# Two-layer recurrent and grouped-attention model forward pass with feed-forward blocks

A Trainium2 kernel in Tile, and a series of changes to it. Each change is traced through the code, then its result is given.

The kernel runs a recurrent block (`layer0`), grouped attention over three groups (`attention`), and two feed-forward blocks (`ffn`). The feed-forward products, printed in `prod` and `mms`, split weights and activations into a high and a low float32r part and accumulate three matmuls per product in PSUM; `up` walks `FLOW`, seven products per pair of weight blocks, and `down` walks three column chunks of 24 spilled activations each. In attention, small closures are queued in `self.quanta` by `window`, `mix` interleaves two lists while keeping each list's own order, and `drain` runs what is left in queue order. Most large tiles share the tag `"s"` of an arena with 38 slots, and Tile derives the waits for tile accesses from the order in which the code reads and writes tiles.

## The inputs

The reference program's inputs, by name, type and shape:

~~~text
x_prompt: float32 [1, 1024, 1024]
x_sample: float32 [8, 1, 1024]
state_lru_h: float32 [1, 8, 1024]
state_conv_a: float32 [1, 8, 3, 1024]
state_ffn_conv: float32 [2, 8, 2, 3072]
cache_k0: float32 [8, 128, 8, 64]
cache_v0: float32 [8, 128, 8, 64]
cache_k1: float32 [8, 512, 8, 64]
cache_v1: float32 [8, 512, 8, 64]
cache_k2: float32 [8, 2048, 8, 64]
cache_v2: float32 [8, 2048, 8, 64]
norm_mix: float32 [2, 1024]
a_w_in: float32 [1, 1024, 2048]
a_conv_w: float32 [1, 4, 1024]
a_conv_b: float32 [1, 1024]
a_gate_a_w: float32 [1, 4, 256, 256]
a_gate_a_b: float32 [1, 1024]
a_gate_x_w: float32 [1, 4, 256, 256]
a_gate_x_b: float32 [1, 1024]
a_lambda: float32 [1, 1024]
a_w_out: float32 [1, 1024, 1024]
kv_norm: float32 [1024]
w_kv: float32 [1024, 3072]
b_w_q: float32 [1, 1024, 1536]
b_w_o: float32 [1, 512, 1024]
norm_ffn: float32 [2, 1024]
ffn_w_up: float32 [2, 1024, 6144]
ffn_conv_w: float32 [2, 3, 3072]
ffn_conv_b: float32 [2, 3072]
ffn_w_down: float32 [2, 3072, 1024]
final_norm: float32 [1024]
~~~

## The kernel

This version passes the check below. Parts that the changes do not touch are left out, as marked.

~~~python
from contextlib import ExitStack, contextmanager
import numpy as np
import concourse.bass as bass
import concourse.bacc as bacc
import concourse.tile as tile
from concourse import mybir
from concourse import bass_utils
F32 = mybir.dt.float32
F32R = mybir.dt.float32r
AF = mybir.ActivationFunctionType
OP = mybir.AluOpType
AX = mybir.AxisListType
T = 1024
NS = 8
NT = T + NS
KD = 8
NF = 24
CH = ((0, 352), (352, 352), (704, 328))
FCH = (CH, ((0, 384), (384, 384), (768, 264)))
HT = NT // 2
HCH = HT // 2
PAIRS = (0, 4, 1, 5, 2, 6, 3, 7)
FORM = {"P1": "A11", "P2": "A12", "P3": "S4", "P4": "A22", "P5": "S1", "P6": "S2", "P7": "S3"}
XFORM = {"P1": "B11", "P2": "B21", "P3": "B22", "P4": "T4", "P5": "T1", "P6": "T2", "P7": "T3"}
ORDER = ("P1", "P6", "P2", "P7", "P5", "P4", "P3")
FLOW = [(0, p) for p in ("P1", "P5", "P2", "P6", "P7")]
FLOW += [(1, "P1"), (1, "P6"), (1, "P2"), (0, "P4"), (0, "P3"), (1, "P7"), (1, "P5"), (1, "P4"), (1, "P3")]
FLOW += [(f, p) for f in range(2, 24) for p in ORDER]
AHEAD = 3
SLOTS = 38
YT = ((0, 3), (3, 6), (6, 8))
WARM = 12
GRP = ((128, 1), (512, 4), (2048, 16))
QKV_ORDER = ((0, 0), (1, 0), (0, 1), (1, 1), (2, 0), (0, 2), (1, 2), (2, 1), (2, 2))
NEG = -1.0e30
COLS = {}
# ... lines 37 to 43 left out
W_IN, W_GATE, W_OUT = 0, 16, 20
W_UP = 28
W_DN = W_UP + 96
W_QKV = W_DN + 48
W_O = W_QKV + 36
NBLK = W_O + 4
# ... lines 50 to 69 left out
class Body:
    def __init__(self, ctx, tc, I, O):
# ... lines 72 to 74 left out
        self.const = ctx.enter_context(tc.tile_pool(name="const", bufs=1))
        self.wp = ctx.enter_context(tc.tile_pool(name="wp", bufs=3))
        self.ar = ctx.enter_context(tc.tile_pool(name="ar", bufs=SLOTS))
        self.dram = ctx.enter_context(tc.tile_pool(name="spill", bufs=1, space=bass.MemoryType.DRAM))
# ... lines 79 to 87 left out
    def p(self, name, a=0, n=None):
        lo, hi = COLS[name]
        n = hi - lo - a if n is None else n
        return self.P1[:, lo + a:lo + a + n]
# ... lines 92 to 106 left out
    def load(self):
# ... lines 108 to 113 left out
        else:
            wr = self.wp.tile([128, 1024], F32, name="wr", tag="wr", bufs=2)
# ... lines 116 to 121 left out
    def prep(self):
# ... lines 123 to 134 left out
        wh, wl = (self.slot(nm, F32R, (128, 1024)) if self.room else
                  self.wp.tile([128, 1024], F32R, name=nm, tag=nm) for nm in ("wh", "wl"))
# ... lines 137 to 139 left out
    def head(self, n):
        i = self.nload
        self.nload = self.nprep = self.ntake = i + 1
        wr = self.wp.tile([128, 1024], F32, name="wr", tag="wr", bufs=2)
        self.nc.sync.dma_start(wr[:, :n], self.I["w"][self.order[i][0]][:, :n])
        self.raw[i] = wr
        wh = self.wp.tile([128, 1024], F32R, name="wh", tag="wh")
        wl = self.wp.tile([128, 1024], F32R, name="wl", tag="wl")
# ... lines 148 to 155 left out
    def take(self):
        i = self.ntake
        while self.nprep <= i:
            self.prep()
        self.ntake += 1
        self.spl.pop(i - 3, None)
        return self.spl[i]
    def pump(self, ahead=2):
        while self.nprep < min(self.ntake + ahead, self.lim):
            self.prep()
        while self.nload < min(self.ntake + ahead + 2 + self.spare, self.lim):
            self.load()
    @contextmanager
    def banks(self, name, units=False):
        with self.tc.tile_pool(name=name, bufs=4 if units else 8, space=bass.MemoryType.PSUM) as p:
            self.psum, self.units, self.half = p, units, None
            yield
    def unit(self):
        return self.psum.tile([128, 2, 512], F32, name="un", tag="un")
    def bank(self):
        if not self.units:
            return self.psum.tile([128, 512], F32, name="bk", tag="bk")
        if self.half is None:
            u = self.unit()
            self.half = u[:, 1]
            return u[:, 0]
        h, self.half = self.half, None
        return h
    def slot(self, nm, dt=F32, shape=(128, NT)):
        return self.ar.tile(list(shape), dt, name=nm, tag="s")
# ... lines 186 to 193 left out
    def drain(self):
        while self.quanta:
            self.quanta.pop(0)()
    def mm(self, ps, cn, w, cols, X, c0, ks, first, last):
        nc = self.nc
        wh, wl = w
# ... lines 200 to 208 left out
    def flush(self):
        while self.defer:
            self.defer.pop(0)()
    def gemm(self, w, cols, X, ks, evac, chunks=CH, defer=False, flush=2):
        new = []
        for ci, (c0, cn) in enumerate(chunks):
# ... lines 215 to 295 left out
    def stream(self, n, h, gain, short):
        nc, k = self.nc, n % 4
        self.hd[n] = self.dram.tile([128, NT], F32, name="hd%d" % n, tag="hd%d" % n)
        nc.sync.dma_start(self.hd[n], h)
        xg = self.XG[n] = self.slot("xg") if short or n == 7 else h
        L = xg[:, :HT]
        T = lambda j: self.TT[k][:, j]
# ... lines 303 to 341 left out
    def rstd_cols(self, c0, cn, ps, accs):
# ... lines 343 to 350 left out
        rc = self.const.tile([128, 24], F32, name="rc", tag="rc", bufs=2)
# ... lines 352 to 363 left out
    def rstd_mid(self, accs=(0,)):
# ... lines 365 to 378 left out
        return [a, b]
    def rstd_chunk(self, ci, bank, piece):
        nc = self.nc
        c0, cn = FCH[1][ci]
# ... lines 383 to 396 left out
    def setup(self):
        nc, I = self.nc, self.I
        self.P1 = self.const.tile([128, NP1], F32, name="P1")
        nc.sync.dma_start(self.P1, I["p1"])
        self.eps = self.const.tile([128, 1], F32, name="eps")
        nc.vector.memset(self.eps, 1e-6)
        self.ones = self.const.tile([128, 128], F32, name="ones")
        nc.vector.memset(self.ones, 1.0)
        self.cst = self.const.tile([128, 384 + 128 + 128 + 32], F32, name="cst")
# ... lines 406 to 409 left out
    def lam(self, pool, c8):
# ... lines 411 to 413 left out
        neg, z, s, s2, acc = [pool.tile([128, 8], F32, name="lam%d" % i) for i in range(5)]
# ... lines 415 to 433 left out
    def layer0(self):
        nc, I, O = self.nc, self.I, self.O
        tc = self.tc
        with tc.tile_pool(name="l0", bufs=1) as pool, self.banks("p0"):
            tmp = self.slot
            def side(nm, dt=F32):
                return pool.tile([128, NT], dt, name=nm, tag="rg", bufs=7)
            P2 = pool.tile([128, 64 + 192], F32, name="P2")
            U = [pool.tile([128, 3 + NT], F32, name="U%d" % i, tag="rg", bufs=7) for i in range(2)]
            for u in U:
                nc.vector.memset(u[:, 0:3], 0.0)
            st_c = pool.tile([128, 8, 11], F32, name="st_c")
            st_h = pool.tile([128, 8, 9], F32, name="st_h")
# ... lines 447 to 462 left out
            X = {}
# ... lines 464 to 484 left out
            preA = pool.tile([128, 8, 8], F32, name="preA")
            tA = pool.tile([128, 8, 8], F32, name="tA")
# ... lines 487 to 493 left out
            XC = {}
            YX = {}
            GT = {}
            Y = {}
# ... lines 498 to 523 left out
                def post():
                    nc.scalar.activation(GT[j], GT[j], AF.Gelu_apprx_tanh)
                    yj = self.slot("y%d" % j)
                    nc.vector.tensor_tensor(yj, HS[j], GT[j], op=OP.mult)
                    Y[j] = yj
                return ev
            HS = {}
            def gates(b, w):
                R, IG = {}, {}
# ... lines 533 to 549 left out
                A, Q = {}, {}
# ... lines 551 to 579 left out
            c8 = self.const.tile([128, 8], F32, name="c8")
# ... lines 581 to 607 left out
            hx = {}
            def fetch(n):
                hx[n] = self.slot("h%d" % n)
                nc.sync.dma_start(hx[n], I["x"][n])
# ... lines 612 to 617 left out
                def post():
                    if n == 7:
                        self.drain()
                    self.stream(n, hx[n], gf, False)
# ... lines 622 to 638 left out
    def open_ffn(self, l):
        self.raw_f = {}
        self.load_f(l, 0)
    def load_f(self, l, f):
        if f >= NF:
            return
        wu = self.wp.tile([128, 1024], F32, name="wr", tag="wr", bufs=2)
        wg = self.slot("wg", F32, (128, 1024)) if f else self.wp.tile([128, 1024], F32, name="wr", tag="wr", bufs=2)
        self.nc.sync.dma_start(wu, self.I["w"][up_idx(l, f, 1)])
        self.nc.sync.dma_start(wg, self.I["w"][up_idx(l, f, 0)])
        self.raw_f[f] = {"A11": wu[:, :512], "A12": wu[:, 512:], "A21": wg[:, :512], "A22": wg[:, 512:]}
    def form(self, i):
        if i >= len(FLOW) or i in self.made:
            return
        nc = self.nc
        f, p = FLOW[i]
        src = self.raw_f[f][FORM[p]]
        t = self.wp.tile([128, 1024], F32R, name="wf", tag=("wh", "wl")[i % 2])
        nc.scalar.activation(t[:, :512], src, AF.Copy)
        nc.vector.tensor_tensor(t[:, 512:], src, t[:, :512].bitcast(F32), op=OP.subtract)
        self.made[i] = t
    def sums(self, f, part, mk):
        if f >= NF:
            return
        r = self.raw_f[f]
        for d, a, b, op in ((("S1", "A21", "A22", OP.add), ("S2", "S1", "A11", OP.subtract)),
                            (("S3", "A11", "A21", OP.subtract), ("S4", "A12", "S2", OP.subtract)))[part]:
            r[d] = mk(d)[:, :512]
            self.nc.gpsimd.tensor_tensor(r[d], r[a], r[b], op=op)
    def first_forms(self):
        self.made = {}
        ss = self.slot("ss", F32, (128, 2, HT))
        return [lambda: self.sums(0, 0, lambda d: ss[:, int(d[1]) - 1])] + [lambda i=i: self.form(i) for i in range(3)]
    def ffn(self, l, last):
        with self.tc.tile_pool(name="ffn%d" % l, bufs=1) as pool:
            with self.banks("pu%d" % l, True):
                later = self.up(l, pool)
            with self.banks("pd%d" % l):
                self.down(l, last, later)
    def up(self, l, pool):
        nc, I, O = self.nc, self.I, self.O
        P3 = pool.tile([128, 2, NF, 8], F32, name="P3")
        nc.sync.dma_start(P3, I["p3"][l])
        U = [pool.tile([128, 3 + NT], F32, name="V%d" % i) for i in range(2)]
        st = pool.tile([128, NF, 10], F32, name="st_f")
        pre = pool.tile([128, NF, 8], F32, name="pre")
        tp = pool.tile([128, NF, 8], F32, name="tp")
        fw = self.p("fw", l * 72, 72).rearrange("p (k f) -> p k f", k=3)
        fb = self.p("fb", l * 24, 24)
        def half(nm):
            return pool.tile([128, HT], F32, name=nm, tag="hs", bufs=9)
        self.halves = half
        self.sums(0, 1, half)
        self.load_f(l, 1)
        for u in U:
            nc.gpsimd.memset(u[:, 0:3], 0.0)
        for s in range(2):
            nc.gpsimd.tensor_tensor(pre if s == 0 else tp, P3[:, s],
                                    fw[:, s].unsqueeze(2).to_broadcast([128, NF, 8]), op=OP.mult)
        nc.gpsimd.tensor_tensor(pre, pre, tp, op=OP.add)
        self.ad = [self.dram.tile([128, NT], F32, name="ad%d" % f, tag="ad%d" % f) for f in range(NF)]
        cup, T1, u2, u3, made, order = {}, {}, {}, {}, self.made, FLOW
        v = nc.vector
        two = lambda t: t.rearrange("p (c n) -> p c n", c=2)
        def prod(i):
            u = self.unit()
            w = made.pop(i)
            B = [self.F[XFORM[order[i][1]], k] for k in range(4)]
            for c in range(2):
                c0 = c * HCH
                for k in range(4):
                    wh, wl = w[:, k * 128:k * 128 + 128], w[:, 512 + k * 128:640 + k * 128]
                    xh, xl = (B[k][:, j, c0:c0 + HCH] for j in range(2))
                    ps = u[:, c, :HCH]
                    nc.tensor.matmul(ps, wh, xh, start=(k == 0), stop=False)
                    nc.tensor.matmul(ps, wh, xl, start=False, stop=False)
                    nc.tensor.matmul(ps, wl, xh, start=False, stop=(k == 3))
            return u[:, :, :HCH]
# ... lines 717 to 723 left out
        def add(o, a, b):
            v.tensor_tensor(two(o), a, two(b), op=OP.add)
        def evac(f, p, ps):
            u = U[f % 2]
            if p == "P1":
                cup[f] = self.slot("cup")
                nc.scalar.activation(two(cup[f][:, :HT]), ps, AF.Copy)
                if f == 0:
                    nc.scalar.activation(two(cup[f][:, HT:]), ps, AF.Copy)
            elif p == "P6":
                u2[f] = half("u2")
                add(u2[f], ps, cup[f][:, HT:] if f == 0 else cup[f][:, :HT])
            elif p == "P2":
                add(cup[f][:, :HT], ps, cup[f][:, :HT])
            elif p == "P7":
                u3[f] = half("u3")
                add(u3[f], ps, u2[f])
            elif p == "P5":
                add(cup[f][:, HT:], ps, u2[f])
                add(u2[f], ps, u3[f])
                v.tensor_tensor(u[:, 3 + HT:], u2.pop(f), self.rs[:, HT:], op=OP.mult)
            elif p == "P4":
                add(u3[f], ps, u3[f])
                v.tensor_tensor(u[:, 3:3 + HT], u3.pop(f), self.rs[:, :HT], op=OP.mult)
                T1[f] = self.slot("t1")
                nc.scalar.activation(T1[f], u[:, 3:3 + NT], AF.Identity, scale=fw[:, 2, f:f + 1], bias=fb[:, f:f + 1])
            elif p == "P3":
                add(cup[f][:, HT:], ps, cup[f][:, HT:])
                t1 = T1[f]
                for d in (1, 2):
                    v.scalar_tensor_tensor(t1[:, :T], u[:, 3 - d:3 - d + T], fw[:, 2 - d, f:f + 1],
                                           t1[:, :T], op0=OP.mult, op1=OP.add)
                v.tensor_tensor(t1[:, T:], t1[:, T:], pre[:, f], op=OP.add)
# ... lines 757 to 763 left out
        for i, (f, p) in enumerate(FLOW):
# ... lines 765 to 774 left out
            self.form(i + AHEAD)
            ps = prod(i)
            if i >= len(FLOW) - 2:
                self.make(i - len(FLOW) + 2)
            if (f, p) == (0, "P5"):
                held = ps
            else:
                evac(f, p, ps)
            if i < 8:
                for _ in range(4 if i < 2 else 3):
                    if late:
                        late.pop(0)()
            if f == 0 and p == "P7":
                ra()
            elif f == 0 and p == "P5":
                self.sums(1, 0, half)
            elif (f, p) == (1, "P1"):
                self.load_f(l, 2)
                self.sums(1, 1, half)
                rb()
                evac(0, "P5", held)
            elif p == "P1" and f:
                gelu(f - 1)
                self.load_f(l, f + 2)
                self.roll()
            elif (f, p) == (1, "P7"):
                gelu(0)
            elif (f, p) == (1, "P4"):
                put(0)
                self.load_f(l, 3)
            if p == "P2" and f > 1:
                put(f - 1)
            if f and p == ("P5" if f == 1 else "P2"):
                self.sums(f + 1, 0, half)
            elif f and p == ("P4" if f == 1 else "P7"):
                self.sums(f + 1, 1, half)
        nc.sync.dma_start(O["ffn_old"][l], P3[:, 1])
        def end():
            put(f)
            nc.sync.dma_start(O["ffn_new"][l], st)
        return [lambda: gelu(f), end]
    def fetch(self, i):
        if i < 3 * NF and i not in self.araw:
            c0, cn = self.fch[i // NF]
            self.araw[i] = self.halves("ac")
            self.nc.sync.dma_start(self.araw[i][:, :cn], self.ad[i % NF][:, c0:c0 + cn])
    def make(self, i):
        if i < 3 * NF and i not in self.chunk:
            nc, cn = self.nc, self.fch[i // NF][1]
            self.fetch(i)
            r, self.araw[i] = self.araw[i], None
            t = self.chunk[i] = self.slot("ax", F32R, (128, 2, 384))
            nc.scalar.activation(t[:, 0, :cn], r[:, :cn], AF.Copy)
            nc.vector.tensor_tensor(t[:, 1, :cn], r[:, :cn], t[:, 0, :cn].bitcast(F32), op=OP.subtract)
    def down(self, l, last, later):
# ... lines 830 to 832 left out
        def mms(ps, cn, w, n, x, first, stop):
            wh, wl = (t[:, n * 128:n * 128 + 128] for t in w)
            xh, xl = (x[:, j, :cn] for j in range(2))
            nc.tensor.matmul(ps, wh, xh, start=first, stop=False)
            nc.tensor.matmul(ps, wh, xl, start=False, stop=False)
            nc.tensor.matmul(ps, wl, xh, start=False, stop=stop)
        if last:
            yt = [self.slot("yt", F32, (128, b - a, FCH[l][2][1])) for a, b in YT]
        else:
            self.X = {n: None for n in range(KD)}
        s0 = self.ssq[0] = self.slot("ssq")
        rsf = self.rs
        if last:
            self.rs, self.room, self.spare = self.slot("rs"), 1, 3
        else:
            self.spare = 2
        dd = {}
        def clear(n, ci, ps):
            c0, cn = FCH[l][ci]
            if n % 2 == 0:
                dd["t"] = self.slot("d", F32, (128, 2, HT))
            dd[n] = dd["t"][:, n % 2, :cn]
            v.tensor_tensor(dd[n], ps, rsf[:, c0:c0 + cn], op=OP.mult)
        def join(n, ci):
            c0, cn = FCH[l][ci]
            s = slice(c0, c0 + cn)
            hs = h[n][:, s]
            v.tensor_tensor(hs, dd[n], hs, op=OP.add)
# ... lines 861 to 872 left out
            if last and ci == 2 and n > 5:
                rest.append(sq)
            elif n:
                (v if last and ci == 2 and n > 4 else nc.gpsimd).tensor_tensor(s0[:, s], s0[:, s], sq, op=OP.add)
            return xl
        def final(ci, n):
            c0, cn = FCH[l][ci]
            hs = h[n][:, c0:c0 + cn]
            v.scalar_tensor_tensor(hs, hs, self.p("gfin", n, 1), self.rs[:, c0:c0 + cn], op0=OP.mult, op1=OP.mult)
            nc.sync.dma_start(O["y"][n][:, c0:c0 + cn], hs)
        rest, todo = [], []
        back = lambda: None
        for ci, (c0, cn) in enumerate(FCH[l]):
            bk = [self.bank() for _ in range(KD)]
            ps = [b[:, :cn] for b in bk]
            late = 0
            if ci and last:
                late = 5
                b7 = bk[7]
                ra, rb = self.rstd_chunk(ci - 1, lambda: b7, lambda j: b7[:, j * 128:j * 128 + 128])
            held = []
            for k in range(NF - 2):
                i = ci * NF + k
                w = self.take()
                self.fetch(i + 4)
                self.pump()
                self.make(i + 1)
                if ci == 0 and 2 <= k < 2 + KD:
                    nc.sync.dma_start(h[k - 2], self.hd[k - 2])
                x = self.chunk.pop(i)
                for n in range(KD - (k < late)):
                    mms(ps[n], cn, w, n, x, k == 0, False)
                if k < late:
                    held.append((w, x))
                    if k == 2:
                        ra()
                    elif k == 3:
                        rb()
                    elif k == late - 1:
                        for j, (w, x) in enumerate(held):
                            mms(ps[7], cn, w, 7, x, j == 0, False)
                        held = []
                if last and ci and 6 <= k < 6 + KD:
                    final(ci - 1, k - 6)
                if ci == 0 and k >= 1 and later:
                    later.pop(0)()
                if todo:
                    todo.pop(0)()
            w = self.take(), self.take()
            i = ci * NF + NF - 2
            for j in range(2, 6):
                self.fetch(i + j)
            self.make(i + 1)
            if i + 2 == len(FCH[l]) * NF:
                self.spare = 0
            self.pump(1)
            self.make(i + 2)
            if i + 2 == len(FCH[l]) * NF and not last:
                self.room = 1
                self.prep()
            x = self.chunk.pop(i), self.chunk.pop(i + 1)
            now = last or ci == 2
            for n in range(KD):
                for j in range(2):
                    mms(ps[n], cn, w[j], n, x[j], False, j == 1)
# ... lines 938 to 944 left out
            if not now:
                def step(n, ci=ci):
                    def g():
                        nonlocal back
                        if n < KD:
                            nxt = join(n, ci)
                        back()
                        back = nxt if n < KD else lambda: None
                    return g
                todo = [step(n) for n in range(KD + 1)]
        self.room = 0
        if last:
            c0, cn = FCH[l][2]
            self.final_tail(c0, cn, yt, [s0[:, c0:c0 + cn]] + rest)
    def final_tail(self, c0, cn, yt, acc):
        nc = self.nc
        ps = self.bank()
        s = slice(c0, c0 + cn)
        for i, a in enumerate(acc):
            nc.tensor.matmul(ps[:, :cn], self.ones, a, start=(i == 0), stop=(i == len(acc) - 1))
        rs = self.rs[:, s]
        nc.scalar.activation(rs, ps[:, :cn], AF.Sqrt, scale=1.0 / 1024, bias=self.eps)
        nc.vector.reciprocal(rs, rs)
        y = self.O["y"]
        for (a, b), v in zip(YT, yt):
            nc.vector.tensor_tensor(v, v, rs.unsqueeze(1).to_broadcast([128, b - a, cn]), op=OP.mult)
            nc.sync.dma_start(bass.AP(tensor=y.tensor, offset=y.offset + a * 128 * NT + c0,
                                      ap=[[NT, 128], [128 * NT, b - a], [1, cn]]), v)
    def attention(self):
        nc, I, O = self.nc, self.I, self.O
        ident, mask = self.ident, self.mask
        X = self.X
        std = lambda k: k * 128
        allk = list(range(KD))
        SW = (1920, 1536, 1024)
        ST = ("S0", "S1", "S0")
        with ExitStack() as ctx:
            pool = ctx.enter_context(self.tc.tile_pool(name="att", bufs=1))
            ctx.enter_context(self.banks("p2"))
            dram = ctx.enter_context(self.tc.tile_pool(name="scr", bufs=2, space=bass.MemoryType.DRAM))
            S, V, QK, oT, OG, W = {}, {}, {}, {}, {}, {}
            mdc = pool.tile([128, 3, 2, 2, 8], F32, name="mdc")
            nM = pool.tile([128, 3, 2, 8], F32, name="nM")
            smp = [pool.tile([128, 3, 4, 8], F32, name="smp%d" % i) for i in range(3)]
            dec_o = pool.tile([128, 4, 8], F32, name="dec_o")
            curz = pool.tile([128, 8, 2], F32, name="curz")
# ... lines 991 to 993 left out
            def ev_qkv(which, hp, g):
                r = GRP[g][1]
                def ev(ps, ci, c0, cn):
                    if ci == 0:
                        QK[which, hp, g] = slot("qkv"[which])
                    t = QK[which, hp, g]
                    pc = min(cn, T - c0)
                    o = t[:, 0:T].rearrange("p (r n) -> p n r", r=r)[:, c0 // r:(c0 + pc) // r, :]
                    nc.vector.tensor_tensor(o, ps[:, :pc].rearrange("p (n r) -> p n r", r=r),
                                            self.rs[:, c0:c0 + pc].rearrange("p (n r) -> p n r", r=r), op=OP.mult)
                    if ci == 2:
                        nc.vector.tensor_tensor(smp[which][:, g, hp], ps[:, pc:cn], self.rs[:, T:], op=OP.mult)
                return ev
            def blocks(g):
                res = []
                for i in range(8):
                    if g == 0:
                        res.append((i, [0] if i == 0 else [i - 1, i], 0 if i == 0 else 128 + 256 * (i - 1)))
                    elif g == 1:
                        r, m = divmod(i, 2)
                        res.append((i, [2 * r] if m == 0 else [2 * r, 2 * r + 1], r * 384 + 128 * m))
                    else:
                        res.append((i, [i], 128 * i))
                return res
            def outs(which, hp, g):
                t = QK[which, hp, g]
                o = O["p%s%d" % ("qkv"[which], g)][hp]
                if g == 0:
                    nc.sync.dma_start(o, t[:, 896:1024])
                elif g == 1:
                    nc.sync.dma_start(o, t[:, 0:T].rearrange("p (r n) -> p r n", r=4)[:, :, 128:])
                else:
                    nc.sync.dma_start(o, t[:, 0:T])
            def q_qk(hp, g):
                out = []
                def score(i, kb, off, h):
                    def f():
                        if i == 0 and h == 0:
                            S[g] = pool.tile([128, 2, SW[g]], F32, name="S%d" % g, tag=ST[g])
                        q, k = QK[0, hp, g], QK[1, hp, g]
                        rows = slice(64 * h, 64 * h + 64)
                        n = 128 * len(kb)
                        ps = self.bank()
                        nc.tensor.matmul(ps[:, :n], q[rows, i * 128:(i + 1) * 128],
                                         k[rows, kb[0] * 128:kb[0] * 128 + n], start=True, stop=True)
                        m0 = 256 if g == 2 else 256 - n
                        nc.vector.tensor_tensor_reduce(S[g][:, h, off:off + n], ps[:, :n], mask[:, m0:m0 + n],
                                                       1.0, -3.0e38, op0=OP.add, op1=OP.max,
                                                       accum_out=mdc[:, g, 0, h, i:i + 1])
                    return f
                def neg(a):
                    def f():
                        nc.vector.tensor_scalar(nM[:, g, :, 4 * a:4 * a + 4], mdc[:, g, 0, :, 4 * a:4 * a + 4],
                                                -0.125, None, op0=OP.mult)
                    return f
                for i, kb, off in blocks(g):
                    out += [score(i, kb, off, h) for h in range(2)]
                    if i % 4 == 3:
                        out.append(neg(i // 4))
                return out + [lambda: outs(1, hp, g)]
            def q_ex(hp, g):
                def f(a, h):
                    def e():
                        for i, kb, off in blocks(g)[4 * a:4 * a + 4]:
                            sl = S[g][:, h, off:off + 128 * len(kb)]
                            nc.scalar.activation(sl, sl, AF.Exp, scale=0.125, bias=nM[:, g, h, i:i + 1],
                                                 accum_out=mdc[:, g, 1, h, i:i + 1])
                    return e
                return [f(a, h) for a in range(2) for h in range(2)]
            def q_rows(hp, g):
                def t():
                    ps = self.bank()
                    nc.tensor.transpose(ps[:32, 0:128], mdc[:, g].rearrange("p m h i -> p (m h i)"), ident)
                    rt = pool.tile([32, 128], F32, name="rt", tag="rt", bufs=1)
                    nc.vector.tensor_copy(rt, ps[:32, 0:128])
                    st["rt"] = rt
                def o():
                    dm[g] = dram.tile([4096], F32, name="dm%d" % g, tag="dm%d" % g)
                    nc.sync.dma_start(dm[g].rearrange("(q c) -> q c", q=32), st["rt"])
                return [t, o]
            def q_weights(hp):
# ... lines 1075 to 1090 left out
                def e1():
                    M = st["M"]
                    E = pool.tile([16, 3, 2, 64], F32, name="E", tag="E")
# ... lines 1094 to 1109 left out
                def o():
                    dw = dram.tile([6144], F32, name="dw", tag="dw")
# ... lines 1112 to 1116 left out
                def f():
                    W[g] = slot("W", F32, (128, T))
                    dw = st["dw"]
                    for h in range(2):
                        nc.sync.dma_start(W[g][64 * h:64 * h + 64],
                                          bass.AP(tensor=dw.tensor, offset=dw.offset + g * 2048 + h * 1024,
                                                  ap=[[0, 64], [1, 1024]]))
                return f
            def q_comb(hp, g):
                def f():
                    if g == 0:
                        oT[hp] = slot("oT%d" % hp)
                        nc.vector.tensor_tensor(oT[hp][:, :T], OG[0], W[0], op=OP.mult)
                        return
                    if hp < 3:
                        nc.gpsimd.tensor_tensor(OG[g], OG[g], W[g], op=OP.mult)
                    elif g == 1:
                        nc.vector.tensor_tensor(OG[g], OG[g], W[g], op=OP.mult)
                    nc.vector.tensor_tensor(oT[hp][:, :T], oT[hp][:, :T], OG[g], op=OP.add)
                return f
            def q_v(hp, g):
                def f(a):
                    def e():
                        if a == 0:
                            V[g] = slot("Vt", F32, (128, 8, 128))
                        v = QK[2, hp, g]
                        ps = self.bank()
                        for j in range(4):
                            b = 4 * a + j
                            nc.tensor.transpose(ps[:, j * 128:(j + 1) * 128], v[:, b * 128:(b + 1) * 128], ident)
                        nc.scalar.activation(V[g][:, 4 * a:4 * a + 4].rearrange("p i d -> p (i d)"), ps, AF.Copy)
                    return e
                return [f(0), f(1), lambda: outs(2, hp, g)]
            def q_pv(hp, g, pre=False):
                tr, pv, both = [], [], []
                bl = blocks(g)
                pts = {}
                def trans(key, h, us):
                    def f():
                        n = 128 * len(us)
                        ps = self.bank()
                        for j, (i, kb, off) in enumerate(us):
                            nc.tensor.transpose(ps[:, j * 128:(j + 1) * 128], S[g][:, h, off:off + 128], ident)
                        if pre:
                            if h == 0:
                                pts["t", key[0]] = slot("k")
                            pt = pts["t", key[0]][:, 512 * h:512 * h + 512]
                        else:
                            if key == (0, 0, 0):
                                st["pt"] = slot("pt", F32, (128, 2, 512))
                            st["n"] = st.get("n", 0) + 1
                            pt = st["pt"][:, st["n"] % 2]
                        nc.scalar.activation(pt[:, :n], ps[:, :n], AF.Copy)
                        pts[key] = pt
                    return f
                def prod(key, a, h, us, fl):
                    def f():
                        if ("ob", a) not in pts:
                            pts["ob", a] = self.bank()
                        ob = pts["ob", a]
                        for j, (i, kb, off) in enumerate(us):
                            c = (i % 4) * 128
                            nc.tensor.matmul(ob[64 * h:64 * h + 64, c:c + 128], V[g][:, kb, 64 * h:64 * h + 64],
                                             pts[key][:, j * 128:(j + 1) * 128], start=fl[j][0], stop=fl[j][1])
                    return f
                def evac(a):
                    def f():
                        ob = pts["ob", a]
                        r = GRP[g][1]
                        if a == 0:
                            OG[g] = slot("og", F32, (128, T))
                        if g == 0:
                            nc.vector.tensor_copy(OG[g][:, a * 512:(a + 1) * 512], ob)
                            return
                        vw = lambda t: t.rearrange("p (n r) -> p r n", r=r)[:, a * r // 2:(a + 1) * r // 2, :]
                        src = ob.rearrange("p (r n) -> p r n", r=r // 2)
                        if pre:
                            nc.vector.tensor_tensor(vw(OG[g]), src, vw(W[g]), op=OP.mult)
                        else:
                            nc.vector.tensor_copy(vw(OG[g]), src)
                    return f
                pend = []
                for a in range(2):
                    for h in range(2):
                        us, fl = [], []
                        for i, kb, off in bl[4 * a:4 * a + 4]:
                            for x, b in enumerate(kb):
                                us.append((i, b, off + 128 * x))
                                fl.append((x == 0, x == len(kb) - 1))
                        for c in range(0, len(us), 4):
                            t = trans((a, h, c), h, us[c:c + 4])
                            m = prod((a, h, c), a, h, us[c:c + 4], fl[c:c + 4])
                            tr.append(t)
                            pv.append(m)
                            both.append(t)
                            both += pend
                            pend = [m]
                    pv.append(evac(a))
                    pend.append(evac(a))
                return (tr, pv) if pre else both + pend
            def q_dec(hp, g):
                def tr():
                    kd = slot("kd", F32, (128, 1024))
                    nc.sync.dma_start(kd, I["kd"][g * 4 + hp])
                    ps = self.bank()
                    nc.tensor.transpose(ps[:8, 0:128], smp[0][:, g, hp], ident)
                    qr = pool.tile([8, 128], F32, name="qr", tag="qr")
                    nc.vector.tensor_copy(qr, ps[:8, 0:128])
# ... lines 1225 to 1228 left out
                def out():
                    dq = dram.tile([1024], F32, name="dq", tag="dq")
# ... lines 1231 to 1239 left out
                def red():
                    sc = pool.tile([128, 16], F32, name="sc", tag="sc")
                    nc.vector.reduce_sum(sc, dec["kd"].rearrange("p (b d) -> p b d", b=16), axis=AX.X)
                    dec["sc"] = sc
                def fin():
# ... lines 1245 to 1248 left out
                    if g == 0:
                        dec["s"] = pool.tile([16, 3, 129], F32, name="sdec", tag="sdec")
                    nc.vector.tensor_copy(dec["s"][:, g], ps[:16, :129])
                return [tr, out, bc, mul, red, fin]
            def q_dsoft(hp):
                def a():
                    pd = dec["s"]
                    dmx = pool.tile([16, 4], F32, name="dmx", tag="dmx")
# ... lines 1257 to 1266 left out
                def b():
# ... lines 1268 to 1271 left out
                    ptd = pool.tile([128, 3, 16], F32, name="ptd", tag="ptd")
                    nc.vector.tensor_copy(ptd.rearrange("p g b -> p (g b)"), ps[:, 0:48])
                    rc = pool.tile([16, 3, 8], F32, name="rcur", tag="rcur")
# ... lines 1275 to 1281 left out
                    def f():
                        vd[g] = slot("vd", F32, (128, 1024))
                        nc.sync.dma_start(vd[g], I["vd"][g * 4 + hp])
                    return f
                def mul(g):
                    def f():
                        v = vd[g].rearrange("p (b h d) -> p b h d", b=NS, h=2)
                        pb = dec["ptd"][:, g].rearrange("p (b h) -> p b h", b=NS)
                        nc.vector.tensor_tensor(v, v, pb.unsqueeze(3).to_broadcast([128, NS, 2, 64]), op=OP.mult)
                    return f
                def add(g):
                    def f():
                        nc.vector.tensor_tensor(vd[0], vd[0], vd[g], op=OP.add)
# ... lines 1295 to 1314 left out
            def q_dcur(hp):
                def e():
# ... lines 1317 to 1319 left out
                    cur = pool.tile([128, 3, 8], F32, name="cur", tag="cur")
# ... lines 1321 to 1324 left out
                return [e]
            def mix(a, b):
                out, n = [], max(len(a), 1)
                k = 0
                for i, f in enumerate(a):
                    out.append(f)
                    while k < len(b) and (k + 1) * n <= (i + 1) * len(b):
                        out.append(b[k])
                        k += 1
                return out + b[k:]
            nop = lambda: None
            def window(jobs, qs, first=False):
                self.quanta = list(qs)
                self.qslots = 24 * len(jobs) - 4
                if first:
                    w0, w1 = self.take(), self.take()
                    ra, rb = self.rstd_mid()
                    self.multi([(w0, std, jobs[0]), (w1, std, jobs[1])], X, allk, {5: [ra], 6: [rb]})
                else:
                    for ev in jobs:
                        w = self.take()
                        self.pump()
                        self.gemm(w, std, X, allk, ev)
                self.drain()
            H, OX = {}, {}
            def recon(k, eng):
                hk = slot("h%d" % k)
                eng.tensor_tensor(hk, X[k][0].bitcast(F32), X[k][1].bitcast(F32), op=OP.add)
                H[k] = hk
# ... lines 1354 to 1358 left out
            def osample(hp):
                xh, xl = OX[hp]
                nc.scalar.activation(xh[:, T:NT], dec_o[:, hp], AF.Copy)
                nc.vector.tensor_tensor(xl[:, T:NT], dec_o[:, hp], xh[:, T:NT].bitcast(F32), op=OP.subtract)
            def ox_in(hp, tag):
                def f():
                    if tag == "q":
                        t = [slot("ox", F32R) for _ in "hl"]
                    else:
                        o = pool.tile([128, 2, NT], F32R, name="ox", tag=tag)
                        t = o[:, 0], o[:, 1]
                    osplit(hp, *t)
                    osample(hp)
                return f
            late = {}
            for hp in range(4):
# ... lines 1375 to 1392 left out
                window([ev_qkv(2, hp, 0)], [nop] + d[:1]
                       + mix(q_qk(hp, 1), [ex[0], d[1], ex[1], nop, nop, d[2], ex[2], nop, ex[3]]))
                window([ev_qkv(0, hp, 2), ev_qkv(1, hp, 2)],
                       q_v(hp, 0) + mix(q_pv(hp, 0), [d[3]] + q_rows(hp, 0) + d[4:] + q_ex(hp, 1)))
                d = q_dec(hp, 2)
                late["d"] = dp = q_dpv(hp)
                late["red"] = dp[5]
                qw = q_weights(hp)
                ds = q_dsoft(hp)
                ex = q_ex(hp, 2)
                qk = q_qk(hp, 2)
                r1, r2 = q_rows(hp, 1), q_rows(hp, 2)
                w5 = [nop] + d[:1] + mix(qk[:9], [d[1], nop, d[2]]) + mix(qk[9:], ex[:2] + r1 + d[3:4]) + ex[2:]
                window([ev_qkv(2, hp, 1)], w5 + dp[:1])
                if hp < 3:
                    window([ev_qkv(2, hp, 2)], q_v(hp, 1) + mix(
                        q_pv(hp, 1), [nop] + r2[:1] + d[4:5] + r2[1:] + d[5:] + [nop] + qw[:1] + ds[:2] + qw[1:2] + ds[2:]
                        + qw[2:3] + dp[1:2] + qw[3:]))
                    continue
                tr2, pv2 = q_pv(hp, 2, True)
                window([ev_qkv(2, hp, 2)], q_v(hp, 1) + mix(
                    q_pv(hp, 1) + tr2,
                    [ox_in(0, "q"), r2[0], d[4], r2[1], d[5], ds[0], qw[0], ds[1], qw[1], ds[2], qw[2], dp[1], dp[2], qw[3],
# ... lines 1416 to 1422 left out
            def last():
                xh, xl = OX[3] = [slot("ox", F32R) for _ in "hl"]
                o = oT[3]
                for c0, c1 in ((0, 352), (352, 704), (704, T)):
                    s = slice(c0, c1)
                    nc.vector.tensor_tensor(o[:, s], o[:, s], OG[2][:, s], op=OP.add)
                    nc.scalar.activation(xh[:, s], o[:, s], AF.Copy)
                for c0, c1 in ((0, 352), (352, 704), (704, T)):
                    s = slice(c0, c1)
                    nc.vector.tensor_tensor(xl[:, s], o[:, s], xh[:, s].bitcast(F32), op=OP.subtract)
                osample(3)
                for n in (2, 6, 3, 7):
                    recon(n, nc.gpsimd)
            self.F, self.TT, self.XG, self.hd, self.lag = {}, {}, {}, {}, lambda: None
            self.h = H
            gf = self.p("gf1")
            def ev_o(n):
                def ev(ps, ci, c0, cn):
                    hs = H[n][:, c0:c0 + cn]
                    nc.vector.tensor_tensor(hs, ps[:, :cn], hs, op=OP.add)
                    return None if ci < 2 else post
                def post():
                    if n == 2:
                        self.open_ffn(1)
                    elif n == 6:
                        ff = self.first_forms()
                        ff[0]()
                        st["ff"] = ff[1:]
                    elif n == 3:
                        self.quanta, self.qslots = [lambda: None] * 2 + st["ff"], 10
                    elif n == 7:
                        self.drain()
                    self.stream(n, H[n], gf, True)
                return ev
            col = lambda j: (lambda k: j * 512 + k * 128)
            for q in range(4):
                w = self.take()
                if q == 0:
                    self.multi([(w, col(j), ev_o(q + 4 * j)) for j in range(2)], OX, [0, 1, 2, 3],
                               {1: dp[5:] + q_v(3, 2) + [q_comb(3, 0), q_bc(3, 2), q_comb(3, 1)], 2: q_dcur(3) + pv2, 3: [last]})
                    continue
                self.pump()
# ... lines 1465 to 1481 left out
def build_inputs(a):
    f = np.float32
    D = {}
# ... lines 1485 to 1536 left out
OUTS = {"y": (8, 128, NT), "lru": (128, 72), "ca_old": (128, 128), "ca_new": (128, 88),
# ... lines 1538 to 1586 left out
def kernel(**inputs):
    a = {k: np.asarray(v) for k, v in inputs.items()}
    D = build_inputs(a)
    nc = bacc.Bacc("TRN2", target_bir_lowering=False, num_devices=1, dynamic_dma_scratch_size=512)
    I = {n: shaped(n, nc.dram_tensor("in_%s_dram" % n, v.shape, mybir.dt.from_np(v.dtype), kind="ExternalInput").ap())
         for n, v in D.items()}
    O = {n: shaped(n, nc.dram_tensor("out_%s_dram" % n, s, F32, kind="ExternalOutput").ap())
# ... lines 1594 to 1602 left out
~~~

## The check

Each version is built for the chip and then run in the instruction-level simulator with its race detector on. The run must end, and the outputs must be finite and agree with the reference within bounds. A version can fail by a data race (a PSUM bank conflict among them), a semaphore race, a deadlock, NaN or inf, wrong values, a read of memory that it has not written, or a refusal by the build. The simulator fills memory that was never written with NaN and refuses most reads of bytes that still belong to an earlier tile. Tile gives a tile its slot at its first write; tiles of one tag take their slots in the order in which the code first writes them, while other ready work may be reordered; a deadlock over slots is found when the kernel is built.

## Change 1, to the kernel above

This one passes the check and is taken as given; a later change starts from it.

~~~diff
--- before.py
+++ after.py
@@ -670,10 +670,9 @@
         ss = self.slot("ss", F32, (128, 2, HT))
         return [lambda: self.sums(0, 0, lambda d: ss[:, int(d[1]) - 1])] + [lambda i=i: self.form(i) for i in range(3)]
     def ffn(self, l, last):
-        with self.tc.tile_pool(name="ffn%d" % l, bufs=1) as pool:
-            with self.banks("pu%d" % l, True):
+        with self.banks("pf%d" % l, True):
+            with self.tc.tile_pool(name="ffn%d" % l, bufs=1) as pool:
                 later = self.up(l, pool)
-            with self.banks("pd%d" % l):
                 self.down(l, last, later)
     def up(self, l, pool):
         nc, I, O = self.nc, self.I, self.O
@@ -687,7 +686,6 @@
         fb = self.p("fb", l * 24, 24)
         def half(nm):
             return pool.tile([128, HT], F32, name=nm, tag="hs", bufs=9)
-        self.halves = half
         self.sums(0, 1, half)
         self.load_f(l, 1)
         for u in U:
@@ -784,15 +782,16 @@
                 for _ in range(4 if i < 2 else 3):
                     if late:
                         late.pop(0)()
-            if f == 0 and p == "P7":
+            if f == 0 and p == "P6":
                 ra()
+            elif f == 0 and p == "P7":
+                rb()
+                evac(0, "P5", held)
             elif f == 0 and p == "P5":
                 self.sums(1, 0, half)
             elif (f, p) == (1, "P1"):
                 self.load_f(l, 2)
                 self.sums(1, 1, half)
-                rb()
-                evac(0, "P5", held)
             elif p == "P1" and f:
                 gelu(f - 1)
                 self.load_f(l, f + 2)
@@ -816,7 +815,7 @@
     def fetch(self, i):
         if i < 3 * NF and i not in self.araw:
             c0, cn = self.fch[i // NF]
-            self.araw[i] = self.halves("ac")
+            self.araw[i] = self.slot("ac", F32, (128, 384))
             self.nc.sync.dma_start(self.araw[i][:, :cn], self.ad[i % NF][:, c0:c0 + cn])
     def make(self, i):
         if i < 3 * NF and i not in self.chunk:
@@ -845,7 +844,7 @@
         if last:
             self.rs, self.room, self.spare = self.slot("rs"), 1, 3
         else:
-            self.spare = 2
+            self.spare = 1
         dd = {}
         def clear(n, ci, ps):
             c0, cn = FCH[l][ci]
@@ -883,19 +882,19 @@
         rest, todo = [], []
         back = lambda: None
         for ci, (c0, cn) in enumerate(FCH[l]):
-            bk = [self.bank() for _ in range(KD)]
-            ps = [b[:, :cn] for b in bk]
+            us = [self.unit() for _ in range(4)]
+            ps = [us[n // 2][:, n % 2, :cn] for n in range(KD)]
             late = 0
             if ci and last:
                 late = 5
-                b7 = bk[7]
+                b7 = us[3][:, 1]
                 ra, rb = self.rstd_chunk(ci - 1, lambda: b7, lambda j: b7[:, j * 128:j * 128 + 128])
             held = []
             for k in range(NF - 2):
                 i = ci * NF + k
                 w = self.take()
-                self.fetch(i + 4)
                 self.pump()
+                self.fetch(i + 3)
                 self.make(i + 1)
                 if ci == 0 and 2 <= k < 2 + KD:
                     nc.sync.dma_start(h[k - 2], self.hd[k - 2])
@@ -927,9 +926,6 @@
                 self.spare = 0
             self.pump(1)
             self.make(i + 2)
-            if i + 2 == len(FCH[l]) * NF and not last:
-                self.room = 1
-                self.prep()
             x = self.chunk.pop(i), self.chunk.pop(i + 1)
             now = last or ci == 2
             for n in range(KD):
@@ -955,6 +951,7 @@
         self.room = 0
         if last:
             c0, cn = FCH[l][2]
+            self.half = None
             self.final_tail(c0, cn, yt, [s0[:, c0:c0 + cn]] + rest)
     def final_tail(self, c0, cn, yt, acc):
         nc = self.nc
@@ -1431,8 +1428,10 @@
                     s = slice(c0, c1)
                     nc.vector.tensor_tensor(xl[:, s], o[:, s], xh[:, s].bitcast(F32), op=OP.subtract)
                 osample(3)
-                for n in (2, 6, 3, 7):
-                    recon(n, nc.gpsimd)
+                recon(2, nc.vector)
+                recon(6, nc.vector)
+                recon(3, nc.gpsimd)
+                recon(7, nc.vector)
             self.F, self.TT, self.XG, self.hd, self.lag = {}, {}, {}, {}, lambda: None
             self.h = H
             gf = self.p("gf1")
@@ -1442,14 +1441,10 @@
                     nc.vector.tensor_tensor(hs, ps[:, :cn], hs, op=OP.add)
                     return None if ci < 2 else post
                 def post():
-                    if n == 2:
+                    if n == 6:
                         self.open_ffn(1)
-                    elif n == 6:
-                        ff = self.first_forms()
-                        ff[0]()
-                        st["ff"] = ff[1:]
                     elif n == 3:
-                        self.quanta, self.qslots = [lambda: None] * 2 + st["ff"], 10
+                        self.quanta, self.qslots = [lambda: None] * 5 + self.first_forms(), 10
                     elif n == 7:
                         self.drain()
                     self.stream(n, H[n], gf, True)
~~~

## Change 2, to the kernel above

~~~diff
--- before.py
+++ after.py
@@ -1024,31 +1024,38 @@
                     nc.sync.dma_start(o, t[:, 0:T].rearrange("p (r n) -> p r n", r=4)[:, :, 128:])
                 else:
                     nc.sync.dma_start(o, t[:, 0:T])
+            nop = lambda: None
             def q_qk(hp, g):
                 out = []
-                def score(i, kb, off, h):
+                def score(us):
                     def f():
-                        if i == 0 and h == 0:
+                        if us[0][0] == 0:
                             S[g] = pool.tile([128, 2, SW[g]], F32, name="S%d" % g, tag=ST[g])
                         q, k = QK[0, hp, g], QK[1, hp, g]
-                        rows = slice(64 * h, 64 * h + 64)
-                        n = 128 * len(kb)
-                        ps = self.bank()
-                        nc.tensor.matmul(ps[:, :n], q[rows, i * 128:(i + 1) * 128],
-                                         k[rows, kb[0] * 128:kb[0] * 128 + n], start=True, stop=True)
-                        m0 = 256 if g == 2 else 256 - n
-                        nc.vector.tensor_tensor_reduce(S[g][:, h, off:off + n], ps[:, :n], mask[:, m0:m0 + n],
-                                                       1.0, -3.0e38, op0=OP.add, op1=OP.max,
-                                                       accum_out=mdc[:, g, 0, h, i:i + 1])
+                        work = []
+                        for i, kb, off in us:
+                            for h in range(2):
+                                rows = slice(64 * h, 64 * h + 64)
+                                n = 128 * len(kb)
+                                ps = self.bank()
+                                nc.tensor.matmul(ps[:, :n], q[rows, i * 128:(i + 1) * 128],
+                                                 k[rows, kb[0] * 128:kb[0] * 128 + n], start=True, stop=True)
+                                work.append((i, off, h, n, ps))
+                        for i, off, h, n, ps in work:
+                            m0 = 256 if g == 2 else 256 - n
+                            nc.vector.tensor_tensor_reduce(S[g][:, h, off:off + n], ps[:, :n], mask[:, m0:m0 + n],
+                                                           1.0, -3.0e38, op0=OP.add, op1=OP.max,
+                                                           accum_out=mdc[:, g, 0, h, i:i + 1])
                     return f
                 def neg(a):
                     def f():
                         nc.vector.tensor_scalar(nM[:, g, :, 4 * a:4 * a + 4], mdc[:, g, 0, :, 4 * a:4 * a + 4],
                                                 -0.125, None, op0=OP.mult)
                     return f
-                for i, kb, off in blocks(g):
-                    out += [score(i, kb, off, h) for h in range(2)]
-                    if i % 4 == 3:
+                bl = blocks(g)
+                for i in range(0, 8, 2):
+                    out += [score(bl[i:i + 2]), nop]
+                    if i % 4 == 2:
                         out.append(neg(i // 4))
                 return out + [lambda: outs(1, hp, g)]
             def q_ex(hp, g):
@@ -1162,22 +1169,22 @@
                                 pts["t", key[0]] = slot("k")
                             pt = pts["t", key[0]][:, 512 * h:512 * h + 512]
                         else:
-                            if key == (0, 0, 0):
+                            if h == 0:
                                 st["pt"] = slot("pt", F32, (128, 2, 512))
-                            st["n"] = st.get("n", 0) + 1
-                            pt = st["pt"][:, st["n"] % 2]
+                            pt = st["pt"][:, h]
                         nc.scalar.activation(pt[:, :n], ps[:, :n], AF.Copy)
                         pts[key] = pt
                     return f
-                def prod(key, a, h, us, fl):
+                def prod(a, c0, us, fl):
                     def f():
                         if ("ob", a) not in pts:
                             pts["ob", a] = self.bank()
                         ob = pts["ob", a]
                         for j, (i, kb, off) in enumerate(us):
                             c = (i % 4) * 128
-                            nc.tensor.matmul(ob[64 * h:64 * h + 64, c:c + 128], V[g][:, kb, 64 * h:64 * h + 64],
-                                             pts[key][:, j * 128:(j + 1) * 128], start=fl[j][0], stop=fl[j][1])
+                            for h in range(2):
+                                nc.tensor.matmul(ob[64 * h:64 * h + 64, c:c + 128], V[g][:, kb, 64 * h:64 * h + 64],
+                                                 pts[a, h, c0][:, j * 128:(j + 1) * 128], start=fl[j][0], stop=fl[j][1])
                     return f
                 def evac(a):
                     def f():
@@ -1197,20 +1204,18 @@
                     return f
                 pend = []
                 for a in range(2):
-                    for h in range(2):
-                        us, fl = [], []
-                        for i, kb, off in bl[4 * a:4 * a + 4]:
-                            for x, b in enumerate(kb):
-                                us.append((i, b, off + 128 * x))
-                                fl.append((x == 0, x == len(kb) - 1))
-                        for c in range(0, len(us), 4):
-                            t = trans((a, h, c), h, us[c:c + 4])
-                            m = prod((a, h, c), a, h, us[c:c + 4], fl[c:c + 4])
-                            tr.append(t)
-                            pv.append(m)
-                            both.append(t)
-                            both += pend
-                            pend = [m]
+                    us, fl = [], []
+                    for i, kb, off in bl[4 * a:4 * a + 4]:
+                        for x, b in enumerate(kb):
+                            us.append((i, b, off + 128 * x))
+                            fl.append((x == 0, x == len(kb) - 1))
+                    for c in range(0, len(us), 4):
+                        t = [trans((a, h, c), h, us[c:c + 4]) for h in range(2)]
+                        m = prod(a, c, us[c:c + 4], fl[c:c + 4])
+                        tr += t
+                        pv.append(m)
+                        both += t + pend
+                        pend = [m]
                     pv.append(evac(a))
                     pend.append(evac(a))
                 return (tr, pv) if pre else both + pend
@@ -1332,7 +1337,6 @@
                         out.append(b[k])
                         k += 1
                 return out + b[k:]
-            nop = lambda: None
             def window(jobs, qs, first=False):
                 self.quanta = list(qs)
                 self.qslots = 24 * len(jobs) - 4
~~~

Scores are issued two blocks at a time for both heads, and each `prod` multiplies both heads from a `pt` tile allocated per group. Two things are to be checked: whether both halves of `pt` keep their group's transposes until the delayed `prod` reads them, and whether the shorter `qk` list, still cut at 9, keeps each `neg` ahead of the `q_ex` that reads `nM`.

The line `both += t + pend` queues a group's two `trans` closures, head 0 and then head 1, ahead of the previous group's `prod`. At `h == 0` each group takes a new `pt` tile, `pt = st["pt"][:, h]` separates the heads, and `pts[key]` keeps the view that `prod` looks up as `pts[a, h, c0]`. For group 0 with `a == 0`, seven units form groups of four and three. The second group's copies go into a second tile, and the first is released only after its `prod` has read it, so both halves keep their data. If the arena has no free slot, the second tile can wait for that release, because the first group's `prod` reads nothing from the second tile. The heads accumulate in rows 0-63 and 64-127 of `ob`; the PSUM page of the Trainium skill states that groups in different quadrants of a bank are independent.

`q_qk` now returns 11 entries, with `neg(0)` at index 4, the scores of blocks 6 and 7 at 7, `neg(1)` at 9 and `outs` at 10. So `qk[:9]` holds every score and `neg(0)`. Mixing two entries with five gives `neg(1)`, `ex[0]`, `ex[1]`, `outs`, `r1`, `d[3]`, and `ex[2:]` follows. Every `q_ex` step of group 2 reads `nM` columns already written.

Verdict: it passes the check.

Result: the version passed the check.

## Change 3, on top of change 2

~~~diff
--- before.py
+++ after.py
@@ -1406,7 +1406,7 @@
                 ex = q_ex(hp, 2)
                 qk = q_qk(hp, 2)
                 r1, r2 = q_rows(hp, 1), q_rows(hp, 2)
-                w5 = [nop] + d[:1] + mix(qk[:9], [d[1], nop, d[2]]) + mix(qk[9:], ex[:2] + r1 + d[3:4]) + ex[2:]
+                w5 = [nop] + d[:1] + mix(qk[:5], [d[1], nop, d[2]]) + mix(qk[5:], ex[:2] + r1 + d[3:4]) + ex[2:]
                 window([ev_qkv(2, hp, 1)], w5 + dp[:1])
                 if hp < 3:
                     window([ev_qkv(2, hp, 2)], q_v(hp, 1) + mix(
~~~

The list `qk` in `w5` is cut after five entries instead of nine, so that more of the group-2 score work is mixed with `ex[:2]`, `r1` and `d[3:4]`. Two things are to be checked: whether `neg(0)` and the scores of blocks 0 to 3 precede `ex[:2]`, and whether `neg(1)` and the scores of blocks 4 to 7 precede `ex[2:]`.

`q_qk` returns 11 entries: scores of blocks 0 and 1, `nop`, scores of blocks 2 and 3, `nop`, `neg(0)`, scores of 4 and 5, `nop`, scores of 6 and 7, `nop`, `neg(1)`, `outs`. The first five therefore end with `neg(0)`, and `mix(qk[:5], [d[1], nop, d[2]])` stands wholly ahead of the second `mix`. `ex[0]` and `ex[1]` read blocks 0 to 3 of `S[2]` and `nM` columns 0 to 3, all written by those five entries.

The second `mix` has six entries in `a` and five in `b`. Its test `(k + 1) * n <= (i + 1) * len(b)` first holds at `i = 1`, as 6 <= 10, and then once at each later `i`. The order is scores 4 and 5, `nop`, `ex[0]`, scores 6 and 7, `ex[1]`, `nop`, the two steps of `r1` around `neg(1)`, `outs`, `d[3]`. Scores 6 and 7 write columns 768 to 1023 of `S[2]`, while `ex[0]` and `ex[1]` rewrite columns 0 to 511. `ex[2:]` is appended after the whole `mix`, so blocks 4 to 7 and `neg(1)` precede it.

Verdict: it passes the check.

Result: the version passed the check.

## Change 4, on top of change 3

~~~diff
--- before.py
+++ after.py
@@ -1169,9 +1169,10 @@
                                 pts["t", key[0]] = slot("k")
                             pt = pts["t", key[0]][:, 512 * h:512 * h + 512]
                         else:
-                            if h == 0:
+                            if key == (0, 0, 0):
                                 st["pt"] = slot("pt", F32, (128, 2, 512))
-                            pt = st["pt"][:, h]
+                            st["n"] = st.get("n", 0) + 1
+                            pt = st["pt"][:, st["n"] % 2]
                         nc.scalar.activation(pt[:, :n], ps[:, :n], AF.Copy)
                         pts[key] = pt
                     return f
~~~

In the non-`pre` path, `pt` becomes one slot per `q_pv` call, its two halves taken in turn through `st["n"]`, instead of a new slot for each group. Two things are to be checked: whether each half of `pt` still holds its own group's transposes when the delayed `prod` reads it, and whether the two heads of one group always get different halves.

A group's `trans` closures come in the order head 0, head 1, and `both += t + pend` places the previous group's `prod` after both. Four `trans` calls therefore run before the first `prod`. `st["n"]` rises by one in each, so with two halves they take p, 1-p, p, 1-p of the single `pt` tile. The second group's head 0 lands on the first group's head 0, and head 1 likewise.

For group 0 with `a == 0` the groups have four and three units. The second group's copies write columns 0 to 383 of both halves. Then `prod(a, c0, us, fl)` for `c0 == 0` reads `pts[a, h, c0]`, views of those same halves. Tile follows the order of the code, so the matmuls wait for the overwriting copies and multiply the first three units' values by weights of the next group. There is no race, only the wrong data.

The heads of one group do get different halves, since their two calls are consecutive `trans` calls and the count advances by one. That leaves the overwrite standing: `OG[g]`, and through it `oT` and the attention output, hold wrong numbers.

Verdict: it gives wrong values.

Result: the version gave wrong values.

~~~text
output 0 (1, 1024, 1024): relative error 6.386e-01 (under 2e-2 is asked for); farthest at (0, 741, 726): 74.2804183959961 for -52.4201545715332
output 1 (8, 1, 1024): relative error 1.091e-05 (under 2e-2 is asked for); farthest at (1, 0, 155): -25.13396644592285 for -25.13177490234375
output 2 (1, 1, 1024): relative error 3.810e-06 (under 2e-2 is asked for); farthest at (0, 0, 177): -5.814019680023193 for -5.814146995544434
output 3 (1, 8, 1024): relative error 2.571e-06 (under 2e-2 is asked for); farthest at (0, 2, 137): 6.694425582885742 for 6.694469928741455
output 4 (1, 1, 3, 1024): relative error 4.194e-07 (under 2e-2 is asked for); farthest at (0, 0, 0, 21): 5.626992702484131 for 5.626979827880859
[cut]
~~~

## Change 5, on top of change 1

~~~diff
--- before.py
+++ after.py
@@ -919,9 +919,9 @@
                     todo.pop(0)()
             w = self.take(), self.take()
             i = ci * NF + NF - 2
-            for j in range(2, 6):
-                self.fetch(i + j)
+            self.fetch(i + 2)
             self.make(i + 1)
+            self.fetch(i + 3)
             if i + 2 == len(FCH[l]) * NF:
                 self.spare = 0
             self.pump(1)
~~~

At the end of each chunk `down` now fetches only `i + 2` before `make(i + 1)` and `i + 3` after it, instead of four chunks ahead of it. Two things are to be checked: whether the `ac` and `ax` tiles get their arena slots without a wait on a later release, and whether every `araw` entry, lookahead gaps included, is loaded before `make` reads it.

Take `ci == 0`, where `i` is 22 at the chunk's end. The loop's `self.fetch(i + 3)` reached 24 at `k == 21`, so the `ac` tiles of 23 and 24 are live and `fetch(24)` returns at once. `make(23)` uses one up, `fetch(25)` adds one, and `make(24)` uses another. The version it starts from holds 23 to 27 here, five tiles. In the next chunk `k == 0` fetches 27 and makes 25; `k == 1` fetches 28 and, inside `make(26)`, 26. That gives three live, the same 26, 27 and 28 that the version it starts from holds there. No `ac` is first written earlier than it was, and every `ax` keeps its place, so at no point of the code are more arena tiles held than in that passing version.

Index 26, like 50 after the second chunk, is a gap in the lookahead. `make` runs `self.fetch(i)` before `r, self.araw[i] = self.araw[i], None`, so its DMA is issued there, and Tile holds the ScalarE copy and VectorE subtraction until the tile is written. Index 2 is fetched earlier, in `up`. In the last chunk 72 and 73 fail `i < 3 * NF`. Every read follows its load.

Verdict: it passes the check.

Result: the version passed the check.

## Change 6, to the kernel above

~~~diff
--- before.py
+++ after.py
@@ -1402,7 +1402,7 @@
                 ex = q_ex(hp, 2)
                 qk = q_qk(hp, 2)
                 r1, r2 = q_rows(hp, 1), q_rows(hp, 2)
-                w5 = [nop] + d[:1] + mix(qk[:9], [d[1], nop, d[2]]) + mix(qk[9:], ex[:2] + r1 + d[3:4]) + ex[2:]
+                w5 = [nop] + d[:1] + mix(qk[:5], [d[1], nop, d[2]]) + mix(qk[5:], ex[:2] + r1 + d[3:4]) + ex[2:]
                 window([ev_qkv(2, hp, 1)], w5 + dp[:1])
                 if hp < 3:
                     window([ev_qkv(2, hp, 2)], q_v(hp, 1) + mix(
~~~

The list `qk` in `w5` is cut after five entries instead of nine, so that later group-2 scores are mixed with `ex[:2]`, `r1` and `d[3:4]`. Two things are to be checked: whether `neg(0)` has written `nM` for group 2 before `ex[0]` and `ex[1]` read it, and whether the scores in `S[2]` that each `q_ex` step reads are already written.

For group 2, `q_qk` returns 19 entries: eight scores of blocks 0 to 3, `neg(0)` at index 8, eight scores of blocks 4 to 7, `neg(1)`, `outs`. The cut at five leaves 14 entries for the second `mix`, which begin with three scores, and `neg(0)` is the fourth. Against them stand five entries headed by `ex[0]`. The test `(k + 1) * n <= (i + 1) * len(b)` holds for `k = 0` at `i = 2`, as 14 <= 15. `ex[0]` is thus queued just ahead of `neg(0)`.

`ex[0]` passes `bias=nM[:, g, h, i:i + 1]` for blocks 0 to 3. At `hp == 0` the `q_qk(hp, 1)` entries, two windows before, filled `nM` for group 1, so the tile has its slot, but the group 2 columns await `neg(0)`. Their bytes still belong to an earlier tile. At `hp` 1 to 3 the same order would use the previous `hp`'s maxima, but `hp == 0` comes first.

The scores themselves are in place: `ex[0]` follows the third of the three entries, head 1 of block 3, `ex[1]` follows at `i = 5`, and `ex[2:]` comes after everything. The `nM` read alone is refused, and a chip would use leftover bytes as the bias.

Verdict: it reads memory that it has not written, or goes out of bounds.

Result: the version read memory that it had not written, or went out of bounds.

~~~text
RuntimeError: Attempt to read data for sbuf tensor nM_11542 (id: 1123) accessed memory that's potentially conflicting with
  - P3_3177 (line 680, 
~~~
